# A change to a kernel

A Trainium2 kernel in Tile for eight cores. Each change is traced through the code before it is run; then its result is given, and at the end why.

## The inputs

From the reference program:

~~~python
D_MODEL = 1024
BATCH = 1
SEQ = 512
DEPTH = 2
CHUNK = 64
N_EVEN = (DEPTH + 1) // 2
N_ODD = DEPTH // 2
D_MIX = D_MODEL
D_A = D_MIX // 2
A_HEADS = 8
A_HEAD_DIM = D_A // A_HEADS
A_CONV = 4
LRU_C = 8.0
D_B = D_MIX // 2
B_GROUPS = 8
B_GROUP_DIM = D_B // B_GROUPS
SGU_BLOCK = 128
N_HEADS = 16
HEAD_DIM = D_MODEL // N_HEADS
N_PREV_CHUNKS = 8
BAND = (N_PREV_CHUNKS + 1) * CHUNK
MAX_REL = 256
N_REL = 2 * MAX_REL + 1
D_FF = 2752
FFN_CONV = 3
EPS = 1e-6
NEG_INF = -1e30
kernel_name = "hybrid_rglru_sgu_bandattn_convffn"
~~~

The reference program's inputs, by name, type and shape, before any split over the cores:

~~~text
x: bfloat16 [1, 512, 1024]
norm_ab: bfloat16 [1, 1024]
w_in_ab: bfloat16 [1, 1024, 2048]
lru_conv_w: bfloat16 [1, 4, 512]
lru_conv_b: bfloat16 [1, 512]
lru_gate_r_w: bfloat16 [1, 8, 64, 64]
lru_gate_r_b: bfloat16 [1, 512]
lru_gate_i_w: bfloat16 [1, 8, 64, 64]
lru_gate_i_b: bfloat16 [1, 512]
lru_lambda: bfloat16 [1, 512]
sgu_ln_g: bfloat16 [1, 512]
sgu_ln_b: bfloat16 [1, 512]
sgu_w: bfloat16 [1, 8, 128, 128]
sgu_b: bfloat16 [1, 8, 128]
w_out_ab: bfloat16 [1, 1024, 1024]
norm_attn: bfloat16 [1, 1024]
w_qkv: bfloat16 [1, 1024, 3072]
rel_bias: bfloat16 [1, 16, 513]
w_o: bfloat16 [1, 1024, 1024]
norm_ffn: bfloat16 [2, 1024]
ffn_w_up: bfloat16 [2, 1024, 5504]
ffn_conv_w: bfloat16 [2, 3, 5504]
ffn_conv_b: bfloat16 [2, 5504]
ffn_w_down: bfloat16 [2, 2752, 1024]
norm_final: bfloat16 [1024]
~~~

## The kernel

This version passes the check below. Parts that the changes do not touch are left out, as marked.

~~~python
from concourse import mybir
import concourse.bass as bass
from concourse.masks import make_identity
ALL8 = ("core_a", "core_b", "hbm")
GROUPS = [list(range(8))]
PIECES = [(0, 256), (256, 512)]
T = 512
KT = 8
FF = 344
FFT = [128, 128, 88]
PAD = 4
LRU_C = 8.0
EPS = 1e-6
BF = mybir.dt.bfloat16
F16 = mybir.dt.float16
# ... lines 16 to 42 left out
class K:
    def __init__(self, tc, ins, outs):
        self.tc = tc
        self.nc = tc.nc
        self.ins = {k: v[:] for k, v in ins.items()}
# ... lines 48 to 62 stand in the diff
        nc.scalar.copy(rb[:, PAD + s : PAD + e], psb[:])
    def load(self):
        nc, ins = self.nc, self.ins
        W = self.wpool
        dma = nc.sync.dma_start
        x = ins["x"][0]
        self.xin = W.tile([128, 4, 1024], BF, name="xin")
        self.w_in = W.tile([128, KT, 256], BF, name="w_in")
        self.w_in16 = W.tile([128, KT, 256], F16, name="w_in16")
        self.w_out = W.tile([128, KT, 128], BF, name="w_out")
        self.w_o = W.tile([128, KT, 128], BF, name="w_o")
        self.w_qkv = W.tile([128, KT, 3, 128], BF, name="w_qkv")
        self.w_up = [W.tile([128, KT, 2, FF], BF, name=f"w_up{l}") for l in range(2)]
        self.w_dn = [W.tile([128, 3, KT, 128], BF, name=f"w_dn{l}") for l in range(2)]
        self.xs = W.tile([128, 4, 128], BF, name="xs")
        self.prA = W.tile([8, 128], BF, name="prA")
# ... lines 79 to 84 left out
        self.relraw = W.tile([2, 513], BF, name="relraw")
        self.reltab = W.tile([2, 640], BF, name="reltab")
        self.relr = W.tile([128, 2, 512], BF, name="relr")
        self.relw = W.tile([128, 2, 512], BF, name="relw")
        prA, prB = self.prA, self.prB
        adma = nc.scalar.dma_start
        nc.vector.memset(prA[:], 0.0)
        nc.vector.memset(prB[:], 0.0)
# ... lines 93 to 109 stand in the diff
        g(out=self.gates[64:65, 0, :], in_=ins["lru_gate_r_b"])
        g(out=self.gates[64:65, 1, :], in_=ins["lru_gate_i_b"])
        g(out=self.sguw[:], in_=ins["sgu_w"][0, 0])
        g(out=self.bsrow[:], in_=ins["sgu_b"][0])
        g(out=self.lnb_b[:], in_=ins["sgu_ln_b"].broadcast_to([128, 64]))
        dma(
# ... lines 116 to 118 left out
        dma(out=prB[48:49, :], in_=ins["norm_attn"])
        dma(out=prB[49:51, :], in_=ins["norm_ffn"])
        dma(out=prB[51:52, :], in_=ins["norm_final"].unsqueeze(0))
        wo = ins["w_out_ab"][0]
        dma(out=self.w_out[0:64, :, :], in_=wo[0:512, :].rearrange("(r p) c -> p r c", p=64))
        dma(out=self.w_out[64:128, :, :], in_=wo[512:1024, :].rearrange("(r p) c -> p r c", p=64))
        cw = ins["ffn_conv_w"].rearrange("l k (g c) -> (l k g) c", g=2)
        cb = ins["ffn_conv_b"].rearrange("l (g c) -> (l g) c", g=2)
        for t in range(3):
# ... lines 128 to 166 stand in the diff
        self.ident = W.tile([128, 128], BF, name="ident")
        make_identity(nc, self.ident[:])
        self.ident16 = W.tile([128, 128], F16, name="ident16")
        nc.gpsimd.tensor_copy(self.ident16[:], self.ident[:])
        self.powc = W.tile([128, 1], F32, name="powc")
        nc.gpsimd.memset(self.powc[:, 0:1], -0.5)
        self.tiny = W.tile([64, 1], F32, name="tiny")
        nc.gpsimd.memset(self.tiny[:], 1e-30)
        self.ones = W.tile([128, 128], BF, name="ones")
        nc.gpsimd.memset(self.ones[:], 1.0)
        self.mean1 = W.tile([128, 1], BF, name="mean1")
        nc.gpsimd.memset(self.mean1[:], 1.0 / 1024)
        self.ones_r = W.tile([128, 128], F32R, name="ones_r")
        nc.gpsimd.memset(self.ones_r[:].bitcast(F32), 1.0)
        self.xT = W.tile([128, KT, PAD + T], BF, name="xT")
        nc.gpsimd.memset(self.xT[:, :, 0:PAD], 0.0)
        self.rb = [W.tile([128, PAD + T], F32, name=f"rb{i}") for i in range(2)]
        for b in self.rb:
            nc.gpsimd.memset(b[:, 0:PAD], 0.0)
        self.ac = W.tile([65, T], F16, name="ac")
        nc.gpsimd.memset(self.ac[64:65, :], 1.0)
        for st in range(2):
            nc.gpsimd.memset(self.x_recv[st][0][:, :, 0:1], 0.0)
# ... lines 190 to 207 stand in the diff
        pa = self.pa
        sp = W.tile([64, 8], F32, name="sp")
        lam = pa[0:64, 5:6]
# ... lines 211 to 217 stand in the diff
        nc.vector.tensor_tensor(sp[:, 6:7], sp[:, 4:5], sp[:, 2:3], ALU.add)
# ... lines 219 to 230 stand in the diff
        )
        self.sguC = W.tile([128, 128], F32, name="sguC")
        nc.vector.tensor_copy(self.sguC[64:128, :], psc[64:128, :])
# ... lines 234 to 244 stand in the diff
        nc.vector.tensor_scalar(self.pc[:, 1:48:2], self.pc[:, 1:48:2], 0.5, None, ALU.mult)
    def prep_bias(self):
        nc = self.nc
        flip = self.wpool.tile([128, 128], BF, name="flip")
        nc.gpsimd.memset(flip[:], 0.0)
        nc.gpsimd.affine_select(
            out=flip[:], in_=flip[:], compare_op=ALU.not_equal, fill=1.0, base=-127,
# ... lines 252 to 300 stand in the diff
        n = e - s
        nt = n // 128
        xT = self.xT
        st = {}
        psv = self.ps.tile([128, nt, 64], F32, tag="acc", bufs=2, name="psv")
        for t in range(nt):
            for k in range(KT):
                nc.tensor.matmul(
                    psv[:, t, :],
                    lhsT=xT[:, k, PAD + s + t * 128 : PAD + s + (t + 1) * 128],
                    rhs=self.w_in16[:, k, 192:256],
# ... lines 312 to 324 stand in the diff
                start=k == 0, stop=k == KT - 1,
            )
        self.mx[j] = dict(psv=psv, psz=psz, psg=psg)
    def mixer_v(self, j, rstd):
        nc = self.nc
        s, e = PIECES[j]
        n = e - s
        nt = n // 128
        st = self.mx[j]
        W = self.work
        gv = W.tile([128, nt, 64], F32, tag="gv", name="gv")
        for t in range(nt):
            nc.scalar.activation(gv[:, t, :], st["psv"][:, t, :], AF.Gelu_apprx_tanh, scale=rstd[:, t : t + 1])
# ... lines 338 to 345 stand in the diff
        n = e - s
        st = self.mx[j]
        W = self.work
        rb, pa = self.rb[1], self.pa
# ... lines 350 to 368 stand in the diff
        s, e = PIECES[j]
        n = e - s
# ... lines 371 to 377 stand in the diff
        nc.scalar.activation(th[:], psr[:], AF.Tanh, scale=0.5)
# ... lines 379 to 394 stand in the diff
        nc.vector.scalar_tensor_tensor(ia[:], a[:], 1.0, ix[:], ALU.add, ALU.mult)
        u = W.tile([64, n], F32, tag="lu", bufs=1, name="lu")
        nc.vector.tensor_tensor(u[:], ia[:], sq[:], ALU.mult)
        h = self.hs
        init = 0.0 if s == 0 else h[:, s - 1 : s]
# ... lines 400 to 405 stand in the diff
        n = e - s
        nt = n // 128
        W = self.work
        st = self.mx[j]
        mv = self.small.tile([128, nt, 2], F32, tag="mv", name="mv")
        rv = self.ln_recv[j][:].rearrange("p r (t f) -> p r t f", f=6)
        for t in range(nt):
            nc.vector.bn_aggr(mv[:, t, :], rv[:, :, t, :])
        rstd = self.small.tile([128, nt], F32, tag="lnr", name="lnr")
        nc.vector.tensor_scalar(rstd[:], mv[:, :, 1], EPS, None, ALU.add)
        self.rstd(rstd[:], rstd[:])
        vn = W.tile([128, nt, 64], F16, tag="vn", name="vn")
        for t in range(nt):
# ... lines 419 to 425 stand in the diff
            )
        y = self.ypay[j]
        m = W.tile([128, n], F32, tag="sgm", name="sgm")
        nc.vector.scalar_tensor_tensor(
            m[64:128, :].rearrange("p (t i) -> p t i", i=128),
            psm[64:128, :].rearrange("p (t i) -> p t i", i=128),
            self.pa[64:128, 6:7],
            self.sguC[64:128, :].unsqueeze(1).broadcast_to([64, nt, 128]),
            ALU.mult,
# ... lines 435 to 441 stand in the diff
    def bcast(self, recv, src):
        sem = self.sem()
# ... lines 444 to 450 stand in the diff
        n = e - s
# ... lines 452 to 458 stand in the diff
        n = e - s
        nt = n // 128
        xr = self.xres[:, s:e]
        nc.vector.tensor_tensor(xr, xr, ps[:], ALU.add)
        g = self.pc[:, gcol : gcol + 1]
# ... lines 464 to 470 stand in the diff
                start=True, stop=True,
            )
        if stage < 3:
            nc.vector.tensor_scalar(pay[:, 0 : n // 2].bitcast(BF), xr, g, None, ALU.mult)
# ... lines 475 to 488 stand in the diff
        n = e - s
        nt = n // 128
        recv = self.x_recv[stage][j]
        ss = self.small.tile([128, nt], F32, tag="nss", name="nss")
        nc.vector.tensor_reduce(
            ss[:], recv[:, :, 1 + n // 2 : 1 + n // 2 + nt].rearrange("p r t -> p t r"), AX.X, ALU.add
        )
        rstd = self.small.tile([128, nt], F32, tag="nrs", name="nrs")
        self.rstd(rstd[:], ss[:])
# ... lines 498 to 557 stand in the diff
        n = e - s
        ps = self.ps.tile([128, n], F32, tag="acc", bufs=2, name="psd")
        for t in range(3):
            m = FFT[t]
            recv = self.h_recv[l][j][t]
            for r in range(8):
                nc.tensor.matmul(
# ... lines 565 to 571 stand in the diff
        n = e - s
        rb = self.rb[stage % 2][:, PAD + s : PAD + e]
        xg = self.x_recv[stage][j]
        for i, dst in enumerate((self.qT, self.kT)):
            ps = self.ps.tile([128, n], F32, tag="acc", bufs=2, name="psqk")
            for k in range(KT):
                nc.tensor.matmul(
                    ps[:], lhsT=self.w_qkv[:, k, i, :], rhs=xg[:, k, 1 : 1 + n // 2].bitcast(BF),
# ... lines 580 to 586 stand in the diff
            ps = self.ps.tile([128, 128], F32, tag="acc", bufs=2, name="psv2")
            tt = t - s // 128
            for k in range(KT):
                nc.tensor.matmul(
                    ps[:], lhsT=xg[:, k, 1 + tt * 64 : 1 + (tt + 1) * 64].bitcast(BF), rhs=self.w_qkv[:, k, 2, :],
# ... lines 592 to 640 stand in the diff
        n = e - s
        nt = n // 128
        recv = self.x_recv[3][j]
        rstd = self.norm_stats(j, 3)
        for t in range(nt):
            fo = self.work.tile([128, 8, 128], BF, tag="asb", name="fo")
            nc.vector.tensor_scalar(
                fo[:], recv[:, :, 1 + t * 64 : 1 + (t + 1) * 64].bitcast(BF), rstd[:, t : t + 1], None, ALU.mult
            )
            nc.sync.dma_start(
                out=self.out[0, s + t * 128 : s + (t + 1) * 128, :], in_=fo[:].rearrange("p r c -> p (r c)")
            )
    def build(self):
        tc, nc = self.tc, self.nc
        NP = len(PIECES)
        self.nsem = 0
        self.mx = [None] * NP
# ... lines 658 to 663 left out
        ):
# ... lines 665 to 678 left out
            self.qT = kp.tile([128, T], F16, name="qT")
            self.kT = kp.tile([128, T], F16, name="kT")
            self.vt = kp.tile([128, 4, 128], F16, name="vt")
            self.hs = kp.tile([64, T], F32, name="hs")
            shared = [*self.ln_recv, *self.y_recv]
            shared = [t[:] for t in shared]
            for st in range(2):
                shared += [t[:, :, 1:] for t in self.x_recv[st]]
            for j in range(NP):
# ... lines 688 to 736 stand in the diff
~~~

## The check

Each version is built for the chip and then run in the instruction-level simulator with its race detector on. The run must end, and the outputs must be finite and agree with the reference within bounds. A version can fail by a data race, a semaphore race, a deadlock, NaN or inf, wrong values, a read of memory that it has not written, or a refusal by the build. The simulator fills memory that was never written with NaN and refuses most reads of bytes that still belong to an earlier tile. Tile gives a tile its slot at its first write; tiles of one tag take their slots in the order in which the code first writes them, while other ready work may be reordered; a deadlock over slots is found when the kernel is built. The race detector takes semaphore waits and drains, with what follows from them, as order. Queue order serves between TensorE's matmuls and transposes, except in the row-tile case below; on another engine it does not order a compute instruction's write after an earlier compute instruction's read, whatever the distance. It also counts as data races, when nothing orders them, two engines on one PSUM bank and 32-partition quadrant, reads included; two matmuls from different row tiles of one tiling mode into one bank and quadrant; and two Pool instructions in which different Q7 cores both read or both write the same 16 partitions, the cores being counted from each operand's start partition. A wait on an engine's compute instruction covers its earlier compute instructions. Most reads of SBUF or PSUM bytes last written under another tensor's name are refused, padding included.

## Change 1, to the kernel above

~~~diff
--- before.py
+++ after.py
@@ -48,15 +48,18 @@
         self.out = outs[0]
     def rstd(self, out, ms):
         self.nc.gpsimd.tensor_tensor(out, ms, self.powc[:, 0:1].broadcast_to(list(ms.shape)), ALU.pow)
-    def row_bcast(self, rb, j, rstd):
-        nc = self.nc
-        s, e = PIECES[j]
-        n = e - s
-        nt = n // 128
+    def row_diag(self, j, rstd):
+        nt = (PIECES[j][1] - PIECES[j][0]) // 128
         dg = self.work.tile([128, nt, 128], F32R, tag="dg", name="dg")
-        psb = self.ps.tile([128, n], F32, tag="misc", bufs=3, name="psb")
         for t in range(nt):
-            nc.vector.tensor_scalar(dg[:, t, :], self.ident[:], rstd[:, t : t + 1], None, ALU.mult)
+            self.nc.vector.tensor_scalar(dg[:, t, :], self.ident[:], rstd[:, t : t + 1], None, ALU.mult)
+        return dg
+    def row_bcast(self, rb, j, dg):
+        nc = self.nc
+        s, e = PIECES[j]
+        n = e - s
+        psb = self.ps.tile([128, n], F32, tag="misc", bufs=2, name="psb")
+        for t in range(n // 128):
             nc.tensor.matmul(
                 psb[:, t * 128 : (t + 1) * 128], lhsT=self.ones_r[:], rhs=dg[:, t, :], start=True, stop=True
             )
@@ -93,17 +96,18 @@
         for t in range(4):
             adma(out=self.xin[:, t, :], in_=x[t * 128 : (t + 1) * 128, :])
         dma(out=self.prN[:], in_=ins["norm_ab"][0].rearrange("(k p) -> k p", p=128))
+        dma(out=prA[0:4, 0:64], in_=ins["lru_conv_w"][0])
+        dma(out=prA[4:5, 0:64], in_=ins["lru_conv_b"])
+        dma(out=prA[5:6, 0:64], in_=ins["lru_lambda"])
+        dma(out=prA[6:7, 64:128], in_=ins["sgu_ln_g"])
         pid = nc.sync.partition_id()
+        self.pid = pid
         wi = ins["w_in_ab"][0]
-        for g, src in enumerate((0, 2, 1, 3)):
+        for g, src in ((3, 3), (0, 0), (1, 2), (2, 1)):
             dma(
                 out=self.w_in[:, :, g * 64 : (g + 1) * 64],
                 in_=wi[:, bass.ds(pid * 64 + 512 * src, 64)].rearrange("(t p) c -> p t c", p=128),
             )
-        adma(out=prA[0:4, 0:64], in_=ins["lru_conv_w"][0])
-        adma(out=prA[4:5, 0:64], in_=ins["lru_conv_b"])
-        adma(out=prA[5:6, 0:64], in_=ins["lru_lambda"])
-        adma(out=prA[6:7, 64:128], in_=ins["sgu_ln_g"])
         g = nc.gpsimd.dma_start
         g(out=self.gates[0:64, 0, :], in_=ins["lru_gate_r_w"][0, 0])
         g(out=self.gates[0:64, 1, :], in_=ins["lru_gate_i_w"][0, 0])
@@ -128,39 +132,48 @@
             off = pid * FF + t * 128
             dma(out=prB[t * 12 : t * 12 + 12, 0 : FFT[t]], in_=cw[:, bass.ds(off, FFT[t])])
             dma(out=prB[36 + t * 4 : 40 + t * 4, 0 : FFT[t]], in_=cb[:, bass.ds(off, FFT[t])])
-        def ffn_up(l):
-            for t in range(2):
-                o = 2752 * t
-                dma(
-                    out=self.w_up[l][:, :, t, :],
-                    in_=ins["ffn_w_up"][l, :, bass.ds(pid * FF + o, FF)].rearrange("(t p) c -> p t c", p=128),
-                )
-        def ffn_dn(l):
-            wd = ins["ffn_w_down"][l].rearrange("(r q) c -> q r c", q=FF)
-            for t in range(3):
-                dma(
-                    out=self.w_dn[l][0 : FFT[t], t, :, :],
-                    in_=wd[t * 128 : t * 128 + FFT[t], :, :],
-                )
-        ffn_up(0)
-        dma(out=self.relraw[:], in_=ins["rel_bias"][0])
-        ffn_dn(0)
-        for s in range(3):
-            dma(
-                out=self.w_qkv[:, :, s, :],
-                in_=ins["w_qkv"][0, :, bass.ds(pid * 128 + 1024 * s, 128)].rearrange(
+        self.load_up(0)
+    def gated(self, after, **kw):
+        d = self.nc.sync.dma_start(**kw)
+        if after is not None:
+            self.tc.add_manual_dep(
+                d.ins, after.name,
+                mybir.DependencyInfo(mybir.DependencyClass.Sync, mybir.DependencyReason.DATA),
+                reason="keep bulk loads behind the exchange",
+            )
+    def load_up(self, l, after=None):
+        for g in range(2):
+            self.gated(
+                after,
+                out=self.w_up[l][:, :, g, :],
+                in_=self.ins["ffn_w_up"][l, :, bass.ds(self.pid * FF + 2752 * g, FF)].rearrange(
                     "(t p) c -> p t c", p=128
                 ),
             )
-        nc.vector.tensor_copy(self.reltab[:, 255:639], self.relraw[:, 512:128:-1])
-        nc.vector.tensor_copy(self.reltab[:, 0:255], self.relraw[:, 512:513].broadcast_to([2, 255]))
+    def load_dn(self, l, after=None):
+        wd = self.ins["ffn_w_down"][l].rearrange("(r q) c -> q r c", q=FF)
+        for t in range(3):
+            self.gated(
+                after, out=self.w_dn[l][0 : FFT[t], t, :, :], in_=wd[t * 128 : t * 128 + FFT[t], :, :]
+            )
+    def load_attn(self, after=None):
+        nc, ins = self.nc, self.ins
+        self.gated(after, out=self.relraw[:], in_=ins["rel_bias"][0])
+        nc.gpsimd.tensor_copy(self.reltab[:, 255:639], self.relraw[:, 512:128:-1])
+        nc.gpsimd.tensor_copy(self.reltab[:, 0:255], self.relraw[:, 512:513].broadcast_to([2, 255]))
+        for s in range(3):
+            self.gated(
+                after,
+                out=self.w_qkv[:, :, s, :],
+                in_=ins["w_qkv"][0, :, bass.ds(self.pid * 128 + 1024 * s, 128)].rearrange(
+                    "(t p) c -> p t c", p=128
+                ),
+            )
         scr = nc.dram_tensor("rel_scratch", [2, 640], BF)
-        dma(out=scr[:, 0:639], in_=self.reltab[:, 0:639])
+        self.gated(None, out=scr[:, 0:639], in_=self.reltab[:, 0:639])
         for h in range(2):
-            dma(out=self.relr[:, h, :], in_=bass.AP(scr, h * 640, [[1, 128], [1, 512]]))
-        dma(out=self.w_o[:], in_=ins["w_o"][0].rearrange("(r p) c -> p r c", p=128))
-        ffn_up(1)
-        ffn_dn(1)
+            self.gated(None, out=self.relr[:, h, :], in_=bass.AP(scr, h * 640, [[1, 128], [1, 512]]))
+        self.gated(after, out=self.w_o[:], in_=ins["w_o"][0].rearrange("(r p) c -> p r c", p=128))
     def prep(self):
         nc = self.nc
         W = self.wpool
@@ -190,18 +203,19 @@
     def prep2(self):
         nc = self.nc
         W = self.wpool
-        pst = self.ps.tile([128, 8], BF, tag="misc", bufs=3, name="pstn")
+        pst = self.ps.tile([128, 8], BF, tag="misc", bufs=2, name="pstn")
         nc.tensor.transpose(pst[:], self.prN[:], self.ident[0:8, 0:8])
         self.pn = W.tile([128, 8], F32, name="pn")
         nc.vector.tensor_copy(self.pn[:], pst[:])
-        for k in range(KT):
-            nc.vector.tensor_scalar(
-                self.w_in16[:, k, :], self.w_in[:, k, :], self.pn[:, k : k + 1], None, ALU.mult
-            )
+    def fold(self, c0, c1):
+        self.nc.vector.tensor_tensor(
+            self.w_in16[:, :, c0:c1], self.w_in[:, :, c0:c1],
+            self.pn[:].unsqueeze(2).broadcast_to([128, KT, c1 - c0]), ALU.mult,
+        )
     def prep3(self):
         nc = self.nc
         W = self.wpool
-        pst = self.ps.tile([128, 8], BF, tag="misc", bufs=3, name="pst")
+        pst = self.ps.tile([128, 8], BF, tag="acc", bufs=2, name="pst")
         nc.tensor.transpose(pst[:], self.prA[:], self.ident[0:8, 0:8])
         self.pa = W.tile([128, 8], F32, name="pa")
         nc.vector.tensor_copy(self.pa[:], pst[:])
@@ -211,7 +225,6 @@
         nc.vector.tensor_scalar(sp[:, 0:1], lam, -1.0, None, ALU.mult)
         nc.vector.tensor_tensor(sp[:, 3:4], lam, sp[:, 0:1], ALU.min)
         nc.vector.tensor_scalar(sp[:, 4:5], sp[:, 0:1], 0.0, None, ALU.max)
-        nc.scalar.preload_act_table_set("natural_log_exp_and_others")
         nc.scalar.activation(sp[:, 1:2], sp[:, 3:4], AF.Exp)
         nc.scalar.activation(sp[:, 2:3], sp[:, 1:2], AF.Ln, bias=1.0)
         nc.scalar.preload_act_table_set("gelu_apprx_tanh_and_others")
@@ -219,12 +232,15 @@
         nc.vector.tensor_scalar(sp[:, 5:6], sp[:, 6:7], 0.25 * LRU_C, None, ALU.mult)
         nc.vector.tensor_scalar(sp[:, 7:8], sp[:, 6:7], -0.5 * LRU_C, None, ALU.mult)
         self.sp = sp
-        psw = self.ps.tile([128, 128], BF, tag="misc", bufs=3, name="psw")
+    def prep4(self):
+        nc = self.nc
+        W = self.wpool
+        psw = self.ps.tile([128, 128], BF, tag="misc", bufs=2, name="psw")
         nc.tensor.transpose(psw[:], self.sguw[:], self.ident[:])
         self.swT = W.tile([128, 128], BF, name="swT")
         nc.vector.tensor_copy(self.swT[:], psw[:])
         nc.vector.memset(self.swT[64:128, 0:64], 0.0)
-        psc = self.ps.tile([128, 128], F32, tag="misc", bufs=3, name="psc")
+        psc = self.ps.tile([128, 128], F32, tag="misc", bufs=2, name="psc")
         nc.tensor.matmul(psc[64:128, :], lhsT=self.lnb_b[:], rhs=self.swT[:], start=True, stop=False)
         nc.tensor.matmul(
             psc[64:128, :], lhsT=self.ones[0:1, 0:64], rhs=self.bsrow[:], start=False, stop=True
@@ -234,11 +250,11 @@
     def prep_res(self):
         nc = self.nc
         self.xres = self.wpool.tile([128, T], F32, name="xres")
-        psx = self.ps.tile([128, T], BF, tag="misc", bufs=3, name="psx")
+        psx = self.ps.tile([128, T], BF, tag="misc", bufs=2, name="psx")
         for t in range(4):
             nc.tensor.transpose(psx[:, t * 128 : (t + 1) * 128], self.xs[:, t, :], self.ident[:])
         nc.vector.tensor_copy(self.xres[:], psx[:])
-        pst = self.ps.tile([128, 52], BF, tag="misc", bufs=3, name="pstb")
+        pst = self.ps.tile([128, 52], BF, tag="misc", bufs=2, name="pstb")
         nc.tensor.transpose(pst[:], self.prB[:], self.ident[0:52, 0:52])
         self.pc = self.wpool.tile([128, 52], F32, name="pc")
         nc.vector.tensor_copy(self.pc[:], pst[:])
@@ -252,49 +268,45 @@
             pattern=[[1, 128]], channel_multiplier=1,
         )
         for h in range(2):
-            psf = self.ps.tile([128, 512], F32, tag="misc", bufs=3, name="psf")
+            psf = self.ps.tile([128, 512], F32, tag="misc", bufs=2, name="psf")
             nc.tensor.matmul(psf[:], lhsT=flip[:], rhs=self.relr[:, h, :], start=True, stop=True)
-            nc.vector.tensor_copy(self.relw[:, h, :], psf[:])
-        nc.vector.memset(self.relw[0:64, :, 448:512], -1e30)
-    def first_stats(self, j):
-        nc = self.nc
-        s, e = PIECES[j]
-        t0, t1 = s // 128, e // 128
-        nt = t1 - t0
-        ss = self.small.tile([128, nt], F32, tag="fn_ss", name="ss")
-        rstd = self.small.tile([128, nt], F32, tag="fn_r", name="rstd")
-        for t in range(t0, t1):
-            acc = ss[:, t - t0 : t - t0 + 1]
-            junk = self.work.tile([128, 1024], BF, tag=f"junk{t % 2}", bufs=1, name="junk")
-            if t % 2 == 0:
-                nc.scalar.activation(junk[:], self.xin[:, t, :], AF.Square, scale=1.0 / 32, accum_out=acc)
-            else:
-                nc.vector.tensor_tensor_reduce(
-                    junk[:], self.xin[:, t, :], self.xin[:, t, :], 1.0 / 1024, 0.0, ALU.mult, ALU.add, acc
-                )
-        nc.vector.tensor_scalar(ss[:], ss[:], EPS, None, ALU.add)
-        self.rstd(rstd[:], ss[:])
+            nc.vector.tensor_scalar(self.relw[:, h, :], psf[:], -1.0, None, ALU.mult)
+        nc.vector.memset(self.relw[0:64, :, 448:512], 1e30)
+    def first_sq(self, t, eng):
+        nc = self.nc
+        acc = self.ss0[:, t : t + 1]
+        junk = self.work.tile([128, 1024], BF, tag=f"junk{eng}", bufs=1, name="junk")
+        if eng == "a":
+            nc.scalar.activation(junk[:], self.xin[:, t, :], AF.Square, scale=1.0 / 32, accum_out=acc)
+        else:
+            nc.vector.tensor_tensor_reduce(
+                junk[:], self.xin[:, t, :], self.xin[:, t, :], 1.0 / 1024, 0.0, ALU.mult, ALU.add, acc
+            )
+    def first_rstd(self, j):
+        t0, t1 = PIECES[j][0] // 128, PIECES[j][1] // 128
+        ss = self.ss0[:, t0:t1]
+        rstd = self.small.tile([128, t1 - t0], F32, tag="fn_r", name="rstd")
+        self.nc.vector.tensor_scalar(ss, ss, EPS, None, ALU.add)
+        self.rstd(rstd[:], ss)
         return rstd
-    def first_T(self, j):
+    def first_T(self, j, tag, bufs):
         nc = self.nc
         s, e = PIECES[j]
         n = e - s
         t0, nt = s // 128, n // 128
         kpb = 1024 // n
+        out = []
         for k0 in range(0, KT, kpb):
-            pst = self.ps.tile([128, kpb, n], BF, tag="misc", bufs=3, name="pstx")
-            for k in range(kpb):
-                for t in range(nt):
+            pst = self.ps.tile([128, kpb, n], BF, tag=tag, bufs=bufs, name="pstx")
+            for t in range(nt):
+                for k in range(kpb):
                     nc.tensor.transpose(
                         pst[:, k, t * 128 : (t + 1) * 128],
                         self.xin[:, t0 + t, (k0 + k) * 128 : (k0 + k + 1) * 128],
                         self.ident[:],
                     )
-            dst = self.xT[:, k0 : k0 + kpb, PAD + s : PAD + e]
-            if (k0 // kpb) % 2 == 0:
-                nc.scalar.copy(dst, pst[:])
-            else:
-                nc.vector.tensor_copy(dst, pst[:])
+            out.append((self.xT[:, k0 : k0 + kpb, PAD + s : PAD + e], pst))
+        return out
     def mixer_mm(self, j):
         nc = self.nc
         s, e = PIECES[j]
@@ -312,13 +324,13 @@
                     start=k == 0,
                     stop=k == KT - 1,
                 )
-        psz = self.ps.tile([128, n + 3], F32, tag="up", bufs=3, name="psz")
+        psz = self.ps.tile([128, n + 3], F32, tag="up", bufs=4, name="psz")
         for k in range(KT):
             nc.tensor.matmul(
                 psz[:], lhsT=self.w_in16[:, k, 0:128], rhs=xT[:, k, PAD + s - 3 : PAD + e],
                 start=k == 0, stop=k == KT - 1,
             )
-        psg = self.ps.tile([128, n], F32, tag="up", bufs=3, name="psg")
+        psg = self.ps.tile([128, n], F32, tag="up", bufs=4, name="psg")
         for k in range(KT):
             nc.tensor.matmul(
                 psg[0:64, :], lhsT=self.w_in16[:, k, 128:192], rhs=xT[:, k, PAD + s : PAD + e],
@@ -338,8 +350,9 @@
         lnst = self.keep.tile([128, nt, 6], F32, name=f"lnst{j}")
         for t in range(nt):
             nc.vector.bn_stats(lnst[:, t, :], gv[:, t, :])
-        self.bcast(self.ln_recv[j][:], lnst[:].rearrange("p t f -> p (t f)"))
+        trig = self.bcast(self.ln_recv[j][:], lnst[:].rearrange("p t f -> p (t f)"))
         st["gv"] = gv
+        return trig
     def mixer_conv(self, j):
         nc = self.nc
         s, e = PIECES[j]
@@ -350,19 +363,19 @@
         z = W.tile([128, n + 3], F32, tag="mz", name="mz")
         nc.vector.tensor_tensor(z[:], st["psz"][:], rb[:, PAD + s - 3 : PAD + e], ALU.mult)
         c = W.tile([64, n], F32, tag="cva", bufs=1, name="cva")
-        nc.scalar.activation(c[:], z[0:64, 3 : 3 + n], AF.Identity, bias=pa[0:64, 4:5], scale=pa[0:64, 3:4])
-        zg = W.tile([64, n], F32, tag="mzg", name="mzg")
-        nc.vector.tensor_tensor(zg[:], st["psg"][0:64, :], rb[0:64, PAD + s : PAD + e], ALU.mult)
+        nc.vector.tensor_scalar(c[:], z[0:64, 3 : 3 + n], pa[0:64, 3:4], pa[0:64, 4:5], ALU.mult, ALU.add)
         c2 = W.tile([64, n], F32, tag="cvb", bufs=1, name="cvb")
         nc.vector.scalar_tensor_tensor(c2[:], z[0:64, 2 : 2 + n], pa[0:64, 2:3], c[:], ALU.mult, ALU.add)
         c3 = W.tile([64, n], F32, tag="cvc", bufs=1, name="cvc")
         nc.vector.scalar_tensor_tensor(c3[:], z[0:64, 1 : 1 + n], pa[0:64, 1:2], c2[:], ALU.mult, ALU.add)
         ac = self.ac
         nc.vector.scalar_tensor_tensor(ac[0:64, s:e], z[0:64, 0:n], pa[0:64, 0:1], c3[:], ALU.mult, ALU.add)
+        zg = W.tile([64, n], F32, tag="mzg", name="mzg")
+        nc.vector.tensor_tensor(zg[:], st["psg"][0:64, :], rb[0:64, PAD + s : PAD + e], ALU.mult)
         ga = W.tile([64, n], F32, tag="ga", name="ga")
         gu = W.tile([128, n], F32, tag="gu", name="gu")
+        nc.scalar.activation(gu[64:128, :], z[64:128, 3 : 3 + n], AF.Gelu_apprx_tanh)
         nc.scalar.activation(ga[:], zg[:], AF.Gelu_apprx_tanh)
-        nc.scalar.activation(gu[64:128, :], z[64:128, 3 : 3 + n], AF.Gelu_apprx_tanh)
         st.update(ga=ga, gu=gu)
     def mixer_gates(self, j):
         nc = self.nc
@@ -371,7 +384,7 @@
         st = self.mx[j]
         W = self.work
         sp = self.sp
-        psr = self.ps.tile([64, 2, n], F32, tag="misc", bufs=3, name="psr")
+        psr = self.ps.tile([64, 2, n], F32, tag="misc", bufs=2, name="psr")
         for g in range(2):
             nc.tensor.matmul(psr[:, g, :], lhsT=self.gates[:, g, :], rhs=self.ac[:, s:e], start=True, stop=True)
         th = W.tile([64, 2, n], F32, tag="th", bufs=1, name="th")
@@ -379,16 +392,24 @@
         tt = W.tile([64, n], F32, tag="tt", bufs=1, name="tt")
         nc.scalar.activation(tt[:], th[:, 0, :], AF.Tanh, bias=sp[:, 5:6], scale=sp[:, 5:6])
         nc.scalar.preload_act_table_set("natural_log_exp_and_others")
+        lg = W.tile([64, n], F32, tag="llg", bufs=1, name="llg")
+        nc.scalar.activation(lg[:], tt[:], AF.Ln, bias=self.tiny[:], scale=0.25)
         a = W.tile([64, n], F32, tag="la", bufs=1, name="la")
         nc.scalar.activation(a[:], th[:, 0, :], AF.Exp, bias=sp[:, 7:8], scale=sp[:, 7:8])
-        lg = W.tile([64, n], F32, tag="llg", bufs=1, name="llg")
-        nc.scalar.activation(lg[:], tt[:], AF.Ln, bias=self.tiny[:], scale=0.25)
         sq = W.tile([64, n], F32, tag="lsq", bufs=1, name="lsq")
         nc.scalar.activation(sq[:], lg[:], AF.Exp, scale=0.5)
         if j < len(PIECES) - 1:
             nc.scalar.preload_act_table_set("gelu_apprx_tanh_and_others")
         else:
             nc.scalar.preload_act_table_set("exp_and_others")
+        st.update(th=th, a=a, sq=sq)
+    def mixer_scan(self, j):
+        nc = self.nc
+        s, e = PIECES[j]
+        n = e - s
+        st = self.mx[j]
+        W = self.work
+        th, a, sq = st["th"], st["a"], st["sq"]
         ix = W.tile([64, n], F32, tag="lix", bufs=1, name="lix")
         nc.vector.scalar_tensor_tensor(ix[:], th[:, 1, :], 1.0, self.ac[0:64, s:e], ALU.add, ALU.mult)
         ia = W.tile([64, n], F32, tag="lia", bufs=1, name="lia")
@@ -400,6 +421,7 @@
         nc.vector.tensor_tensor_scan(h[:, s:e], a[:], u[:], init, ALU.mult, ALU.add)
         y = self.ypay[j]
         nc.vector.tensor_tensor(y[0:64, :], h[:, s:e], st["ga"][:], ALU.mult)
+        return self.bcast(self.y_recv[j][:], y)
     def mixer_sgu(self, j):
         nc = self.nc
         s, e = PIECES[j]
@@ -419,7 +441,7 @@
             nc.vector.tensor_scalar(
                 vn[:, t, :], st["gv"][:, t, :], mv[:, t, 0:1], rstd[:, t : t + 1], ALU.subtract, ALU.mult
             )
-        psm = self.ps.tile([128, n], F32, tag="misc", bufs=3, name="psm")
+        psm = self.ps.tile([128, n], F32, tag="misc", bufs=2, name="psm")
         for t in range(nt):
             nc.tensor.matmul(
                 psm[64:128, t * 128 : (t + 1) * 128], lhsT=vn[:, t, :], rhs=self.swT[:], start=True, stop=True
@@ -435,7 +457,6 @@
             ALU.add,
         )
         nc.vector.tensor_tensor(y[64:128, :], m[64:128, :], st["gu"][64:128, :], ALU.mult)
-        self.bcast(self.y_recv[j][:], y)
     def sem(self):
         self.nsem += 1
         return self.cc.sems[self.nsem - 1]
@@ -444,7 +465,9 @@
         self.cc.remote_dma_broadcast_einops(
             recv, src[:], remote_sem=sem, repeat="R p f -> S p R f"
         )
+        trig = self.nc.cur_bb.bb.instructions[-1]
         self.cc.wait_inc(sem, 16, acquire=[recv])
+        return trig
     def proj_out(self, j, recv, w, stage, gcol):
         nc = self.nc
         s, e = PIECES[j]
@@ -452,7 +475,7 @@
         ps = self.ps.tile([128, n], F32, tag="acc", bufs=2, name="pso")
         for r in range(8):
             nc.tensor.matmul(ps[:], lhsT=w[:, r, :], rhs=recv[:, r, :], start=r == 0, stop=r == 7)
-        self.resid(j, ps, stage, gcol)
+        return self.resid(j, ps, stage, gcol)
     def resid(self, j, ps, stage, gcol):
         nc = self.nc
         s, e = PIECES[j]
@@ -464,7 +487,7 @@
         sq = self.work.tile([128, n], BF, tag="sq", name="sq")
         nc.scalar.activation(sq[:], xr, AF.Square)
         pay = self.xpay[stage][j]
-        pss = self.ps.tile([128, nt], F32, tag="misc", bufs=3, name="pss")
+        pss = self.ps.tile([128, nt], F32, tag="misc", bufs=2, name="pss")
         for t in range(nt):
             nc.tensor.matmul(
                 pss[:, t : t + 1], lhsT=sq[:, t * 128 : (t + 1) * 128], rhs=self.mean1[:],
@@ -475,14 +498,14 @@
         else:
             xg = self.work.tile([128, n], BF, tag="xgf", name="xgf")
             nc.vector.tensor_scalar(xg[:], xr, g, None, ALU.mult)
-            pst = self.ps.tile([128, n], BF, tag="misc", bufs=3, name="pstf")
+            pst = self.ps.tile([128, n], BF, tag="misc", bufs=2, name="pstf")
             for t in range(nt):
                 nc.tensor.transpose(
                     pst[:, t * 128 : (t + 1) * 128], xg[:, t * 128 : (t + 1) * 128], self.ident[:]
                 )
             nc.scalar.copy(pay[:, 0 : n // 2].bitcast(BF), pst[:])
         nc.vector.tensor_scalar(pay[:, n // 2 : n // 2 + nt], pss[:], EPS / 8, None, ALU.add)
-        self.bcast(self.x_recv[stage][j][:, :, 1:], pay)
+        return self.bcast(self.x_recv[stage][j][:, :, 1:], pay)
     def norm_stats(self, j, stage):
         nc = self.nc
         s, e = PIECES[j]
@@ -498,60 +521,86 @@
         return rstd
     def norm_in(self, j, stage):
         nc = self.nc
-        s, e = PIECES[j]
         recv = self.x_recv[stage][j]
+        rstd = self.norm_stats(j, stage)
         if j > 0 and stage != 1:
             m = (PIECES[j - 1][1] - PIECES[j - 1][0]) // 2
             nc.vector.tensor_copy(recv[:, :, 0:1], self.x_recv[stage][j - 1][:, :, m : m + 1])
-        rstd = self.norm_stats(j, stage)
-        self.row_bcast(self.rb[stage % 2], j, rstd)
-        return rstd
-    def ffn_up(self, j, l, stage):
+        return rstd, self.row_diag(j, rstd)
+    def ffn_up(self, j, l, stage, dg, mid=None):
         nc = self.nc
         s, e = PIECES[j]
         n = e - s
         rb = self.rb[stage % 2]
         recv = self.x_recv[stage][j]
         W = self.work
-        for t in range(3):
+        groups = [(t, g) for t in range(3) for g in range(2)]
+        st = {}
+        ret = None
+        def col(t, g, i):
             m = FFT[t]
-            res = []
-            for g in range(2):
-                ps = self.ps.tile([128, n + 2], F32, tag="up", bufs=3, name="psup")
-                for k in range(KT):
-                    nc.tensor.matmul(
-                        ps[0:m, :],
-                        lhsT=self.w_up[l][:, k, g, t * 128 : t * 128 + m],
-                        rhs=recv[:, k, 0 : 1 + n // 2].bitcast(BF),
-                        start=k == 0,
-                        stop=k == KT - 1,
-                    )
-                def col(i):
-                    c = t * 12 + (3 * l + i) * 2 + g if i < 3 else 36 + t * 4 + 2 * l + g
-                    return self.pc[0:m, c : c + 1]
-                z = W.tile([128, n + 2], F16, tag="fz", name="fz")
-                nc.vector.tensor_tensor(z[0:m, :], ps[0:m, :], rb[0:m, PAD + s - 2 : PAD + e], ALU.mult)
-                a = W.tile([128, n], F16, tag="fa", name="fa")
-                nc.scalar.activation(
-                    a[0:m, :], z[0:m, 2 : 2 + n], AF.Identity, bias=col(3), scale=col(2)
-                )
-                b = W.tile([128, n], F16, tag="fb", name="fb")
-                nc.scalar.activation(b[0:m, :], z[0:m, 1 : 1 + n], AF.Copy, scale=col(1))
-                c0 = W.tile([128, n], F16, tag="fc0", name="fc0")
-                nc.vector.scalar_tensor_tensor(
-                    c0[0:m, :], z[0:m, 0:n], col(0), a[0:m, :], ALU.mult, ALU.add
-                )
-                c = W.tile([128, n], F16, tag=f"fd{g}", name="fd")
-                nc.vector.tensor_tensor(c[0:m, :], c0[0:m, :], b[0:m, :], ALU.add)
-                res.append(c)
-            gt, ut = res
+            c = t * 12 + (3 * l + i) * 2 + g if i < 3 else 36 + t * 4 + 2 * l + g
+            return self.pc[0:m, c : c + 1]
+        def first(i):
+            t, g = groups[i]
+            m = FFT[t]
+            ps = st.pop(("ps", i))
+            z = W.tile([128, n + 2], F16, tag="fz", bufs=3, name="fz")
+            nc.vector.tensor_tensor(z[0:m, :], ps[0:m, :], rb[0:m, PAD + s - 2 : PAD + e], ALU.mult)
+            a = W.tile([128, n], F16, tag="fa", name="fa")
+            nc.scalar.activation(
+                a[0:m, :], z[0:m, 2 : 2 + n], AF.Identity, bias=col(t, g, 3), scale=col(t, g, 2)
+            )
+            b = W.tile([128, n], F16, tag="fb", name="fb")
+            nc.scalar.activation(b[0:m, :], z[0:m, 1 : 1 + n], AF.Copy, scale=col(t, g, 1))
+            st[i] = (z, a, b)
+        def second(i):
+            t, g = groups[i]
+            m = FFT[t]
+            z, a, b = st.pop(i)
+            c0 = W.tile([128, n], F16, tag="fc0", name="fc0")
+            nc.vector.scalar_tensor_tensor(
+                c0[0:m, :], z[0:m, 0:n], col(t, g, 0), a[0:m, :], ALU.mult, ALU.add
+            )
+            c = W.tile([128, n], F16, tag=f"fd{g}", name="fd")
+            nc.vector.tensor_tensor(c[0:m, :], c0[0:m, :], b[0:m, :], ALU.add)
+            st[("c", i)] = c
+        def third(t):
+            m = FFT[t]
+            gt, ut = st.pop(("c", 2 * t)), st.pop(("c", 2 * t + 1))
             th = W.tile([128, n], F32, tag="fth", name="fth")
             nc.scalar.activation(th[0:m, :], gt[0:m, :], AF.Tanh, scale=0.5)
             sg = W.tile([128, n], F16, tag="fsg", name="fsg")
             nc.vector.scalar_tensor_tensor(sg[0:m, :], th[0:m, :], 1.0, gt[0:m, :], ALU.add, ALU.mult)
             h = self.hpay[l][j][t]
             nc.vector.tensor_tensor(h[:], sg[0:m, :], ut[0:m, :], ALU.mult)
-            self.bcast(self.h_recv[l][j][t][:], h)
+            return self.bcast(self.h_recv[l][j][t][:], h)
+        for i, (t, g) in enumerate(groups):
+            m = FFT[t]
+            ps = self.ps.tile([128, n + 2], F32, tag="up", bufs=4, name="psup")
+            for k in range(KT):
+                nc.tensor.matmul(
+                    ps[0:m, :],
+                    lhsT=self.w_up[l][:, k, g, t * 128 : t * 128 + m],
+                    rhs=recv[:, k, 0 : 1 + n // 2].bitcast(BF),
+                    start=k == 0,
+                    stop=k == KT - 1,
+                )
+            st[("ps", i)] = ps
+            if i == 0:
+                continue
+            if i == 1:
+                self.row_bcast(rb, j, dg)
+                first(0)
+            first(i)
+            second(i - 1)
+            if i % 2 == 0:
+                third(i // 2 - 1)
+            if i == 4 and mid is not None:
+                ret = mid()
+        second(5)
+        self.htrig = third(2)
+        return ret
     def ffn_down(self, j, l, stage, gcol):
         nc = self.nc
         s, e = PIECES[j]
@@ -565,7 +614,7 @@
                     ps[:], lhsT=self.w_dn[l][0:m, t, r, :], rhs=recv[:, r, :],
                     start=(t == 0 and r == 0), stop=(t == 2 and r == 7),
                 )
-        self.resid(j, ps, stage, gcol)
+        return self.resid(j, ps, stage, gcol)
     def qkv(self, j, stage, rstd):
         nc = self.nc
         s, e = PIECES[j]
@@ -580,7 +629,7 @@
                     start=k == 0, stop=k == KT - 1,
                 )
             if i == 0:
-                nc.vector.scalar_tensor_tensor(dst[:, s:e], ps[:], 0.125, rb, ALU.mult, ALU.mult)
+                nc.vector.scalar_tensor_tensor(dst[:, s:e], ps[:], -0.125, rb, ALU.mult, ALU.mult)
             else:
                 nc.vector.tensor_tensor(dst[:, s:e], ps[:], rb, ALU.mult)
         for t in range(s // 128, e // 128):
@@ -592,49 +641,66 @@
                     start=k == 0, stop=k == KT - 1,
                 )
             nc.scalar.activation(self.vt[:, t, :], ps[:], AF.Copy, scale=rstd[:, tt : tt + 1])
+    def attn_scores(self, qt, h):
+        nc = self.nc
+        W = self.work
+        w = (qt + 1) * 128
+        hp = slice(h * 64, (h + 1) * 64)
+        pss = self.ps.tile([128, w], F32, tag="up", bufs=4, name="pssc")
+        nc.tensor.matmul(
+            pss[:], lhsT=self.qT[hp, qt * 128 : (qt + 1) * 128], rhs=self.kT[hp, 0:w],
+            start=True, stop=True,
+        )
+        sb = W.tile([128, 512], F32, tag="asb", name="asb")
+        mx = self.small.tile([128, 4], F32, tag="amx", bufs=4, name="amx")
+        nc.vector.tensor_tensor_reduce(
+            sb[:, 0:w], pss[:], self.relw[:, h, 512 - w : 512], 1.0, 3.0e38, ALU.add, ALU.min, mx[:, 0:1],
+        )
+        p = W.tile([128, 512], F16, tag="ap", name="ap")
+        nc.scalar.activation(
+            p[:, 0:w], sb[:, 0:w], AF.Exp, bias=mx[:, 0:1], scale=-1.0, accum_out=mx[:, 2:3]
+        )
+        return p, mx
+    def attn_pv(self, qt, h, p, mx, pso):
+        nc = self.nc
+        W = self.work
+        w = (qt + 1) * 128
+        hp = slice(h * 64, (h + 1) * 64)
+        nc.vector.reciprocal(mx[:, 3:4], mx[:, 2:3])
+        nc.vector.tensor_scalar(p[:, 0:w], p[:, 0:w], mx[:, 3:4], None, ALU.mult)
+        pst = self.ps.tile([128, 512], F16, tag="misc", bufs=2, name="pstp")
+        for b in range(qt + 1):
+            nc.tensor.transpose(
+                pst[:, b * 128 : (b + 1) * 128], p[:, b * 128 : (b + 1) * 128], self.ident16[:]
+            )
+        pt = W.tile([128, 512], F16, tag="apt", name="apt")
+        if h == 0:
+            nc.scalar.copy(pt[:, 0:w], pst[:, 0:w])
+        else:
+            nc.vector.tensor_copy(pt[:, 0:w], pst[:, 0:w])
+        for b in range(qt + 1):
+            nc.tensor.matmul(
+                pso[hp, :], lhsT=self.vt[:, b, hp], rhs=pt[:, b * 128 : (b + 1) * 128],
+                start=b == 0, stop=b == qt,
+            )
     def attn(self, j):
         nc = self.nc
         s, e = PIECES[j]
-        W = self.work
         o = self.opay[j]
-        for qt in range(s // 128, e // 128):
-            w = (qt + 1) * 128
-            pso = self.ps.tile([128, 128], F32, tag="acc", bufs=2, name="psov")
-            for h in range(2):
-                hp = slice(h * 64, (h + 1) * 64)
-                pss = self.ps.tile([128, w], F32, tag="up", bufs=3, name="pssc")
-                nc.tensor.matmul(
-                    pss[:], lhsT=self.qT[hp, qt * 128 : (qt + 1) * 128], rhs=self.kT[hp, 0:w],
-                    start=True, stop=True,
-                )
-                sb = W.tile([128, 512], F32, tag="asb", name="asb")
-                mx = self.small.tile([128, 4], F32, tag="amx", name="amx")
-                nc.vector.tensor_tensor_reduce(
-                    sb[:, 0:w], pss[:], self.relw[:, h, 512 - w : 512], 1.0, -3.0e38,
-                    ALU.add, ALU.max, mx[:, 0:1],
-                )
-                nc.vector.tensor_scalar(mx[:, 1:2], mx[:, 0:1], -1.0, None, ALU.mult)
-                p = W.tile([128, 512], F16, tag="ap", name="ap")
-                nc.scalar.activation(p[:, 0:w], sb[:, 0:w], AF.Exp, bias=mx[:, 1:2], accum_out=mx[:, 2:3])
-                nc.vector.reciprocal(mx[:, 3:4], mx[:, 2:3])
-                nc.vector.tensor_scalar(p[:, 0:w], p[:, 0:w], mx[:, 3:4], None, ALU.mult)
-                pst = self.ps.tile([128, 512], F16, tag="misc", bufs=3, name="pstp")
-                for b in range(qt + 1):
-                    nc.tensor.transpose(
-                        pst[:, b * 128 : (b + 1) * 128], p[:, b * 128 : (b + 1) * 128], self.ident16[:]
-                    )
-                pt = W.tile([128, 512], F16, tag="apt", name="apt")
-                if h == 0:
-                    nc.scalar.copy(pt[:, 0:w], pst[:, 0:w])
-                else:
-                    nc.vector.tensor_copy(pt[:, 0:w], pst[:, 0:w])
-                for b in range(qt + 1):
-                    nc.tensor.matmul(
-                        pso[hp, :], lhsT=self.vt[:, b, hp], rhs=pt[:, b * 128 : (b + 1) * 128],
-                        start=b == 0, stop=b == qt,
-                    )
-            nc.vector.tensor_copy(o[:, qt * 128 - s : (qt + 1) * 128 - s], pso[:])
-        self.bcast(self.o_recv[j][:], o)
+        units = [(qt, h) for qt in range(s // 128, e // 128) for h in range(2)]
+        nu = len(units)
+        sc = {}
+        sc[0] = self.attn_scores(*units[0])
+        pso = None
+        for i, (qt, h) in enumerate(units):
+            if i + 1 < nu:
+                sc[i + 1] = self.attn_scores(*units[i + 1])
+            if h == 0:
+                pso = self.ps.tile([128, 128], F32, tag="acc", bufs=2, name="psov")
+            self.attn_pv(qt, h, *sc.pop(i), pso)
+            if h == 1:
+                nc.vector.tensor_copy(o[:, qt * 128 - s : (qt + 1) * 128 - s], pso[:])
+        return self.bcast(self.o_recv[j][:], o)
     def final(self, j):
         nc = self.nc
         s, e = PIECES[j]
@@ -688,49 +754,79 @@
                 shared += [t[:] for t in hr[j]]
             nsem = (1 + 1 + 4 + 6 + 1) * NP
             with tc.collective(replica_groups=GROUPS, shared_outs=shared, sems=nsem) as self.cc:
-                P = range(NP)
-                self.prep()
-                self.load()
-                with tc.manual_schedule(engines={mybir.EngineType.Activation}):
-                    self.prep2()
-                    r0 = self.first_stats(0)
-                    self.first_T(0)
-                    self.prep3()
-                    r1 = self.first_stats(1)
-                    self.first_T(1)
-                    self.row_bcast(self.rb[1], 0, r0)
-                    self.mixer_mm(0)
-                    self.row_bcast(self.rb[1], 1, r1)
-                    self.mixer_v(0, r0)
-                    self.mixer_conv(0)
-                    self.mixer_mm(1)
-                    self.mixer_v(1, r1)
-                    self.mixer_gates(0)
-                    self.mixer_sgu(0)
-                    self.mixer_conv(1)
-                    self.mixer_gates(1)
-                    self.mixer_sgu(1)
-                self.prep_res()
-                for j in P:
-                    self.proj_out(j, self.y_recv[j], self.w_out, 0, 49)
-                for j in P:
-                    self.norm_in(j, 0)
-                    self.ffn_up(j, 0, 0)
-                for j in P:
-                    self.ffn_down(j, 0, 1, 48)
-                self.prep_bias()
-                for j in P:
-                    rstd = self.norm_in(j, 1)
-                    self.qkv(j, 1, rstd)
-                    self.attn(j)
-                for j in P:
-                    self.proj_out(j, self.o_recv[j], self.w_o, 2, 50)
-                for j in P:
-                    self.norm_in(j, 2)
-                    self.ffn_up(j, 1, 2)
-                for j in P:
-                    self.ffn_down(j, 1, 3, 51)
-                for j in P:
-                    self.final(j)
+                E = mybir.EngineType
+                with tc.manual_schedule(engines={E.PE, E.Activation, E.DVE, E.Pool}):
+                    self.body()
+    def body(self):
+        nc = self.nc
+        self.ss0 = self.wpool.tile([128, 4], F32, name="ss0")
+        nc.scalar.preload_act_table_set("natural_log_exp_and_others")
+        self.load()
+        self.prep()
+        self.prep2()
+        TA = self.first_T(0, "misc", 2)
+        self.first_sq(0, "a")
+        self.first_sq(1, "v")
+        r0 = self.first_rstd(0)
+        nc.vector.tensor_copy(*[v[:] for v in TA[0]])
+        nc.vector.tensor_copy(*[v[:] for v in TA[1]])
+        self.prep3()
+        self.first_sq(2, "a")
+        self.first_sq(3, "a")
+        TB = self.first_T(1, "up", 4)
+        dg0 = self.row_diag(0, r0)
+        self.row_bcast(self.rb[1], 0, dg0)
+        self.fold(192, 256)
+        self.fold(0, 64)
+        self.fold(64, 128)
+        r1 = self.first_rstd(1)
+        self.fold(128, 192)
+        nc.scalar.copy(*[v[:] for v in TB[0]])
+        nc.vector.tensor_copy(*[v[:] for v in TB[1]])
+        self.mixer_mm(0)
+        lt0 = self.mixer_v(0, r0)
+        dg1 = self.row_diag(1, r1)
+        self.row_bcast(self.rb[1], 1, dg1)
+        self.mixer_conv(0)
+        self.mixer_mm(1)
+        lt1 = self.mixer_v(1, r1)
+        self.prep4()
+        self.mixer_gates(0)
+        self.mixer_sgu(0)
+        self.load_dn(0, lt1)
+        self.mixer_conv(1)
+        self.mixer_scan(0)
+        self.mixer_gates(1)
+        self.mixer_sgu(1)
+        self.mixer_scan(1)
+        self.prep_res()
+        self.proj_out(0, self.y_recv[0], self.w_out, 0, 49)
+        t = self.proj_out(1, self.y_recv[1], self.w_out, 0, 49)
+        self.load_attn(t)
+        t = self.ffn(0, 0, 48)
+        self.load_dn(1, t)
+        self.prep_bias()
+        P = range(len(PIECES))
+        nrm = self.norm_in(0, 1)
+        for j in P:
+            rstd, dg = nrm
+            self.row_bcast(self.rb[1], j, dg)
+            self.qkv(j, 1, rstd)
+            self.attn(j)
+            if j == 0:
+                nrm = self.norm_in(1, 1)
+        for j in P:
+            self.proj_out(j, self.o_recv[j], self.w_o, 2, 50)
+        self.ffn(1, 2, 51)
+        for j in P:
+            self.final(j)
+    def ffn(self, l, stage, gcol):
+        _, dg0 = self.norm_in(0, stage)
+        _, dg1 = self.ffn_up(0, l, stage, dg0, lambda: self.norm_in(1, stage))
+        if l == 0:
+            self.load_up(1, self.htrig)
+        self.ffn_up(1, l, stage, dg1)
+        self.ffn_down(0, l, stage + 1, gcol)
+        return self.ffn_down(1, l, stage + 1, gcol)
 def kernel(tc, ins, outs):
     K(tc, ins, outs).build()
~~~

### Trace

1. Hunks in order.
- `row_bcast` splits into `row_diag` (work tag `dg`) and `row_bcast(rb, j, dg)`; tag `misc` goes from 3 to 2 buffers.
- `load`: prA DMAs move to the sync queue, the w_in groups are reordered, and bulk loads become `gated` methods with manual dependencies. reltab copies move from vector to Pool.
- `prep2` loses the scaling of w_in16, which becomes `fold`. prep3's transpose moves to tag `acc`. `prep4` takes swT and sguC.
- relw is negated and its mask becomes 1e30. First statistics use a shared `ss0`; `first_T` returns PSUM tiles; `up` gets 4 buffers.
- Mixer: c moves to DVE, gates split into gates and scan, and the y broadcast moves to scan.
- `bcast` returns the last instruction. `norm_in` returns dg. `ffn_up` is software-pipelined with `mid`.
- q is scaled by -0.125; attention is pipelined with a min reduction; `amx` gets 4 buffers.
- `body` runs under a manual schedule of PE, Activation, DVE and Pool.

2. PSUM capacity: `misc` 2 + `up` 4 + `acc` 2 = 8 banks, which is the eight that the Trainium skill's PSUM page gives. The largest tiles are pstx [128,4,256] BF at 2048 bytes, psr [64,2,256] F32 at 2048 bytes and psf [128,512] F32 at 2048 bytes. Each is exactly one bank.

3. Does the fixed order deadlock on slots at the start? misc tiles: pstn (slot 0), TA[0] (slot 1), TA[1] (slot 0 after the `pn` copy, which precedes it in the code). The TA copies on DVE come before psb of `row_bcast(0)`. prep3 takes acc slot 0 and releases it at the `pa` copy. TB takes up slots 0 and 1. `mixer_mm(0)` takes acc slot 1 and up slots 2 and 3. `mixer_mm(1)` takes acc slot 0 and up slots 0 and 1, whose TB copies are already written. Each reuse waits only on earlier code.

4. Cross-engine cycles there? DVE waits for the accumulator of `first_sq(0,"a")` on ACT, which needs only xin. prep3 on ACT waits for DVE's sp columns, and DVE then waits for Exp and Ln; all of that is forward. `first_rstd(1)` waits for squares 2 and 3, placed before it on ACT. No edge points backwards in program order, so no cycle forms.

5. Are all inputs of `mixer_mm(0)` written? The folds cover 192:256, 0:64, 64:128 and 128:192, all 256 columns, before the call. `pn[:].unsqueeze(2).broadcast_to([128, KT, c1 - c0])` matches the [128,8,64] operands, and both SBUF inputs start at partition 0. xT columns 4:260 come from TA; columns 0:4 come from `memset(self.xT[:, :, 0:PAD], 0.0)`. psz for j=1 starts at column 257, written by TA. Complete.

6. The mixer split: gates(0) stores th, a and sq, tags with `bufs=1`. Code order is gates(0), sgu(0), conv(1), scan(0), gates(1), so scan(0)'s reads precede the next writes. ga and gu from conv(0) remain live while conv(1) writes its own, which two slots allow. The default count is on left-out lines. The earlier row_bcast(1, r1) copy stood before mixer_v(0) on the fixed ACT order with both fn_r tiles of `small` live; for `work`, the old gv pair was likewise live together across mixer_v(1) on ACT. Two slots were already needed there.

7. Is y complete when broadcast? sgu(j) writes rows 64:128 and scan(j) writes rows 0:64, then calls `bcast`. In the body, sgu(0) precedes scan(0) and sgu(1) precedes scan(1). swT and sguC come from prep4, before sgu(0). h[:, 255] for piece 1 comes from scan(0). Closed.

8. `ffn_up` by hand. i=0: matmuls only. i=1: matmuls, row_bcast, first(0), first(1), second(0). i=2: first(2), second(1), third(0). i=4: first(4), second(3), third(1), mid. i=5: first(5), second(4). Then second(5) and third(2). At most two PSUM tiles wait for first, of four. z has at most two live of three; a and b two. c entries 2t and 2t+1 exist when third(t) pops them. rb is written before first(0) reads it; for piece 1, columns PAD+254 and PAD+255 come from piece 0's row_bcast.

9. `mid` returns `(rstd, dg)`, unpacked as `_, dg1`. dg0 has been consumed at i=1. The column copy into `recv[:, :, 0:1]` for piece 1 precedes ffn_up(1), so the halo is written before the matmuls.

10. Could remote writes reach an exchange buffer that is still read? The memset loop and `shared` name only `x_recv` 0 and 1, which suggests that stages 2 and 3 reuse them; the deciding lines are left out. If so, stage 2 piece 0 is sent after every core's o(0). Each core's o(0) follows its ffn(0) on the PE and DVE orders, with the halo copy read on DVE earlier still, and a wait on an engine's compute instruction covers its earlier compute instructions. Stage 3 is sent after every core's h of layer 1, after all qkv matmuls. h and o reuse would be ordered the same way.

11. Gated loads: load_dn(0) waits for lt1, load_attn for the last stage-0 broadcast, load_up(1) for `htrig`, set by ffn_up(0) before use, and load_dn(1) for the last stage-1 broadcast. Each trigger is earlier code and needs none of the gated bytes: w_dn[0] is first read in ffn_down, w_qkv in qkv. Pool waits for relraw in `load_attn`, whose gate is a trigger before it. No loop. What the builder does with a Sync manual dependency on that instruction is not shown.

12. reltab on Pool: source 512:128:-1 has 384 elements, destination 255:639 has 384. Both operands are in SBUF on partitions 0 and 1, so no second Q7 core is involved. The scratch read reaches 127+511=638 per row, inside the written 0:639.

13. Sign change: sb = -(s) - bias, min = -max, and Exp with scale -1 and bias min gives exp(s + bias - max). A masked entry of +1e30 gives exp(-1e30) = 0. The start value 3.0e38 suits min. Every sign flips consistently: q, relw and mask.

14. Attention pipelining: at unit i, p and mx of i and i+1 are live; two slots hold both p tiles, mx has four. pssc of h=0 and h=1 come from different row tiles, but `up` gives live ones different banks, and reuse waits for DVE's read. Is pso a conflict? K is 128 for both heads, and they write partitions 0:64 and 64:128, different quadrants, before the DVE copy. The next pso takes the other acc slot.

15. ScalarE sets: Square and copies run under the first preloaded set; Exp and Ln in prep3 use `natural_log_exp_and_others`, which the Trainium skill's ScalarE page says holds both. Gelu follows the preload in prep3.

16. Semaphores: 2 ln, 2 y, 8 x, 12 h and 2 o make 26 = 13·2, one per broadcast. No semaphore is shared.

17. Weighing: no certain or possible fault was met. The riskiest new access is the early halo copy and `norm_in(1)` inside ffn_up(0); it is closed by `third(2)` sending h only after DVE passed that copy. Residual doubt lies in the manual dependency on `instructions[-1]`. The forecast is that the version passes.

Verdict before the run: it passes the check (chance of passing: 77 in 100).

### Result

The version passed the check.

## Why change 1 passed

A near version deadlocked:

~~~text
concourse.bass_interp.DeadlockException: Deadlock detected!
Tile pst_271 (needed by I-272, InstMatmult from kernel.py::219) is waiting for a slot of tag 'misc' of pool 'ps' (bufs=2); all of that tag's slots are held by pstx_249, pstx_258.
If the tiles on a line above must be live at the same time, raise bufs= for their tag or give some of them another tag.
Core 0, ins I-274, InstTensorCopy from kernel.py::221 deadlocked waiting for instruction I-272, InstMatmult from kernel.py::219 to complete in instruction I-274
Core 0, ins I-276, InstTensorScalarPtr from kernel.py::225 deadlocked waiting for instruction I-274, InstTensorCopy from kernel.py::221 to complete in instruction I-276
[cut]
~~~

From that version to this one:

~~~diff
--- before.py
+++ after.py
@@ -216,5 +216,5 @@
         nc = self.nc
         W = self.wpool
-        pst = self.ps.tile([128, 8], BF, tag="misc", bufs=2, name="pst")
+        pst = self.ps.tile([128, 8], BF, tag="acc", bufs=2, name="pst")
         nc.tensor.transpose(pst[:], self.prA[:], self.ident[0:8, 0:8])
         self.pa = W.tile([128, 8], F32, name="pa")
@@ -768,8 +768,8 @@
         self.first_sq(0, "a")
         self.first_sq(1, "v")
-        self.prep3()
         r0 = self.first_rstd(0)
         nc.vector.tensor_copy(*[v[:] for v in TA[0]])
         nc.vector.tensor_copy(*[v[:] for v in TA[1]])
+        self.prep3()
         self.first_sq(2, "a")
         self.first_sq(3, "a")
~~~

The tightest place is tag `misc`, cut to two slots while `first_T(0, "misc", 2)` hands back two tiles that stay live until DVE copies them out. `pstn`, TA[0] and TA[1] are its first three tiles; after the `pn` copy frees one slot, the TA tiles fill both.

In the near version `prep3` stood before the two TA copies and drew `pst` from `misc`. The message says `pst_271` waits for a slot held by `pstx_249` and `pstx_258`. The transpose I-272 therefore could not start, and the DVE copy I-274 (`self.pa`) waited for it, with I-276 behind. The TA copies that would free the slots came later in DVE's order, which `manual_schedule(engines={E.PE, E.Activation, E.DVE, E.Pool})` fixes. That closes the cycle.

Here `pst` uses `tag="acc"`, which nothing holds yet, and both `nc.vector.tensor_copy(*[v[:] for v in TA[...]])` lines precede `self.prep3()`. By the code either edit alone breaks the cycle (not run singly). The deciding rule, from the message and the check's text: a tile takes its slot at its first write, so the slot's release must not sit, on an engine of fixed order, behind an instruction that waits for that write.

In the earlier kernel `first_T(0)` copied each tile out itself, before `prep3`, with three `misc` slots and no fixed DVE order.

On a chip. No chip run of this version is shown, and a pass in the simulator leaves that open.

The trace in hindsight. Step 3 decided it: it placed `pst` on `acc` and found every slot reuse waiting only on earlier code.

Step 2's list of the largest tiles misses `pssc`, which at `w` = 512 is also 2048 bytes; it still fits one bank.

Step 6 is false in "ga and gu from conv(0) remain live while conv(1) writes its own": `gu` is last read in `mixer_sgu(0)`, before `mixer_conv(1)`; only `ga` lasts until `mixer_scan(0)`. Its "Two slots were already needed there" does not follow for `work`: with only Activation's order fixed, DVE could read the first `gv` in `mixer_sgu(0)`, a read that needs no later ACT work, before `mixer_v(1)` wrote the second.

Step 15 is false in "Square and copies run under the first preloaded set": squares 2 and 3, the TB copy and later ones follow the gelu preload in `prep3`.

Steps 6 and 14 rested on the unprinted default slot counts, step 10 on a guessed reuse of `x_recv`, step 11 on an unshown builder rule. The pass settles that, as built, none of these deadlocks or races in the simulator.

To carry over. When a change fixes engine order, cuts a PSUM tag's slots and returns tiles for a later copy-out, list that tag's first writes and check that each slot's freeing copy precedes, in the engine's order, anything waiting on the next tile.
